# A change to a kernel

A Trainium2 kernel in Tile. Each change is traced through the code before it is run; then its result is given, and at the end why.

## The inputs

From the reference program:

~~~python
D_MODEL = 1024
BATCH = 1
SEQ = 512
DEPTH = 1
HEAD_DIM = 64
N_MOBA_HEADS = 6
N_SB_HEADS = 6
N_MEM_HEADS = 4
MOBA_WIDTH = N_MOBA_HEADS * HEAD_DIM
SB_WIDTH = N_SB_HEADS * HEAD_DIM
MEM_WIDTH = N_MEM_HEADS * HEAD_DIM
N_MEM = 256
MOBA_BLOCK = 256
MOBA_TOPK = 3
MOBA_QCHUNK = 64
SB_QBLOCK = 128
N_BUCKETS = 32
MAX_DISTANCE = 128
N_GROUPS = 4
EXPERTS_PER_GROUP = 8
N_EXPERTS = N_GROUPS * EXPERTS_PER_GROUP
EXPERT_TOPK = 2
D_EXPERT = 512
MOE_BLOCK = 256
N_BRANCH = 3
PROJ_WIDTH = 3 * MOBA_WIDTH + 3 * SB_WIDTH + MEM_WIDTH + N_BRANCH * D_MODEL
DEEPNORM_ALPHA = (2.0 * DEPTH) ** 0.25
DEEPNORM_BETA = (8.0 * DEPTH) ** -0.25
LN_EPS = 1e-5
NEG = -1e30
kernel_name = "hybrid_moba_stickbreak_memxattn_hiermoe_deepnorm"
_drawn_inputs = setup_inputs
def setup_inputs(seed: int = 0) -> dict:
    key = jax.random.key(seed)
    ks = jax.random.split(key, 20)
    f32 = jnp.float32
    L, D = DEPTH, D_MODEL
    def nrm(k, shape, scale):
        return jax.random.normal(k, shape, f32) * scale
    return {
        "x": nrm(ks[0], (BATCH, SEQ, D), 1.0),
        "mem": nrm(ks[1], (BATCH, N_MEM, D), 1.0),
        "w_in": nrm(ks[2], (L, D, PROJ_WIDTH), D ** -0.5),
        "w_mem_kv": nrm(ks[3], (L, D, 2 * MEM_WIDTH), D ** -0.5),
        "rel_bias": nrm(ks[4], (N_BUCKETS, N_MOBA_HEADS), 0.5),
        "w_br_moba": nrm(ks[5], (L, MOBA_WIDTH, D), MOBA_WIDTH ** -0.5),
        "w_br_sb": nrm(ks[6], (L, SB_WIDTH, D), SB_WIDTH ** -0.5),
        "w_br_mem": nrm(ks[7], (L, MEM_WIDTH, D), MEM_WIDTH ** -0.5),
        "w_out": nrm(ks[8], (L, D, D), D ** -0.5 * DEEPNORM_BETA),
        "ln1_g": 1.0 + nrm(ks[9], (L, D), 0.02),
        "ln1_b": nrm(ks[10], (L, D), 0.02),
        "w_router_group": nrm(ks[11], (L, D, N_GROUPS), D ** -0.5),
        "b_router_group": nrm(ks[12], (L, N_GROUPS), 0.01),
        "w_router_expert": nrm(ks[13], (L, D, N_EXPERTS), D ** -0.5),
        "b_router_expert": nrm(ks[14], (L, N_EXPERTS), 0.01),
        "w_gate": nrm(ks[15], (L, N_EXPERTS, D, D_EXPERT), D ** -0.5),
        "w_up": nrm(ks[16], (L, N_EXPERTS, D, D_EXPERT), D ** -0.5),
        "w_down": nrm(ks[17], (L, N_EXPERTS, D_EXPERT, D), D_EXPERT ** -0.5 * DEEPNORM_BETA),
        "ln2_g": 1.0 + nrm(ks[18], (L, D), 0.02),
        "ln2_b": nrm(ks[19], (L, D), 0.02),
    }
def setup_inputs(seed=0):
    import zlib
    import numpy as np
    out = dict(_drawn_inputs(seed))
    spreads = {}
    factors = {'b_router_group': 7.592, 'b_router_expert': 7.561, 'ln2_g': 2.913, 'ln2_b': 2.842}
    for name, (base, spread) in spreads.items():
        noise = np.random.default_rng([zlib.crc32(name.encode()), seed]).standard_normal(out[name].shape)
        drawn = base * np.exp(spread * noise) if base else spread * noise
        out[name] = __import__('jax').numpy.asarray(drawn.astype(out[name].dtype))
    for name, factor in factors.items():
        out[name] = (out[name] * factor).astype(out[name].dtype)
    return out
~~~

## The kernel

This version passes the check below. Parts that the changes do not touch are left out, as marked.

~~~python
import math
from contextlib import ExitStack
import numpy as np
import concourse.bass as bass
import concourse.tile as tile
from concourse import mybir
from concourse._compat import with_exitstack
from concourse.masks import make_identity
F32 = mybir.dt.float32
F32R = mybir.dt.float32r
BF16 = mybir.dt.bfloat16
I32 = mybir.dt.int32
U32 = mybir.dt.uint32
AF = mybir.ActivationFunctionType
ALU = mybir.AluOpType
AX = mybir.AxisListType
PSUM = bass.MemoryType.PSUM
DRAM = bass.MemoryType.DRAM
P = 128
S = 512
D = 1024
KT = D // P
TT = S // P
NE = 32
FE = 512
ALPHA = 2.0 ** 0.25
EPS = 1e-5
NEG = -1e30
N_EARLY = 7
WB, LOOK = 2, 1
F_M, F_A, F_B = 3.9, 3.9, 3.9
H = (slice(0, 64), slice(64, 128))
RA, RB, RC, RD = 6, 4, 4, 2
HALF = 2048
MIDP = 8
CW = 184
BIG = 8192.0
SHARED = ((1, 0), (1, 1), (2, 0), (2, 1))
XTB = 2
HTB = 1
FIRST = (2, 1)
OUT = ((0, 0), (0, 1), (1, 0), (1, 1), (2, 0), (3, 0), (2, 1), (3, 1))
ORDER = "G0 G1 T0 G2 L0 T1 G30 L1 R0 G31 A0 T2 L2 T3 R1 L3 R2 A1 R3 A2 A3"
@with_exitstack
def layer(ctx, tc, xT, xn, memT, w_qk, w_v, w_mk, w_mv, w_g, w_o, rb, oh, ln, wr, br,
          we, cst, out):
    nc = tc.nc
    ve, sc, pe, gp = nc.vector, nc.scalar, nc.tensor, nc.gpsimd
    def pool(name, bufs=1, space=None, side=None, waits=None):
        kw = dict(name=name, bufs=bufs)
        if waits is not None:
            kw["reuse_waits"] = waits
        if space is not None:
            kw["space"] = space
        if side is not None:
            kw["side"] = side
        return tc.tile_pool(**kw)
    cpool = ctx.enter_context(pool("const"))
    ident = cpool.tile([P, P], F32, name="ident")
    make_identity(nc, ident)
    sc.preload_act_table_set("natural_log_exp_and_others")
    def after(ins, first):
        tc.add_manual_dep(ins.ins, first.ins.name, mybir.DependencyInfo(mybir.DependencyClass.NoSync, mybir.DependencyReason.DATA),
                          reason="order")
    ostk = ctx.enter_context(ExitStack())
    wstk = ctx.enter_context(ExitStack())
    xstk = ctx.enter_context(ExitStack())
    pstk = ctx.enter_context(ExitStack())
    ps = pstk.enter_context(pool("ps1", space=PSUM))
    yp = wstk.enter_context(pool("yp"))
    gpool = wstk.enter_context(pool("gates"))
    wp = wstk.enter_context(pool("wp"))
    xp = xstk.enter_context(pool("xp"))
    astk = ExitStack()
    xh = xp.tile([P, KT, S], F32R, name="xh")
    xl = xp.tile([P, KT, S], F32R, name="xl")
    yh = yp.tile([P, KT, S], F32R, name="yh")
    yl = yp.tile([P, KT, S], F32R, name="yl")
    vm = xp.tile([P, 2, 256], F32, name="vm")
    km = [[xp.tile([P, 256], F32R, name=f"km{i}{j}") for j in range(2)] for i in range(2)]
    identb = cpool.tile([P, P], BF16, name="identb")
    ve.tensor_copy(identb, ident)
    maskb = cpool.tile([P, P], BF16, name="maskb")
    def split(dst_h, dst_l, src, eng=None):
        if eng is ve:
            ve.tensor_copy(dst_h, src)
        else:
            sc.copy(dst_h, src)
        (gp if eng is gp else ve).tensor_tensor(out=dst_l, in0=src, in1=dst_h.bitcast(F32), op=ALU.subtract)
    def bank(tag):
        return ps.tile([P, 512], F32, name=tag, tag=tag, bufs={"pj": 3, "z": 4, "y": 1}[tag])
    def wload(src, cols=1024, keep=None, parts=1):
        raw = wp.tile([P, 1024], F32, name="wraw", tag="wraw", bufs=3)
        if keep is not None:
            h, l = (keep.tile([P, 1024], F32R, name=f"wo{i}", tag=f"wo{i}", bufs=4) for i in "hl")
        else:
            h = wp.tile([P, 1024], F32R, name="wh", tag="wh", bufs=WB)
            l = wp.tile([P, 1024], F32R, name="wl", tag="wl", bufs=WB)
        for i in range(parts):
            r = slice(i * cols // parts, (i + 1) * cols // parts)
            jobs.last = nc.sync.dma_start(raw[:, r], src[:, r])
            split(h[:, r], l[:, r], raw[:, r], None if keep is None else gp)
        return h, l
    def mm3(o, pairs, start=True, stop=True):
        n = len(pairs)
        for i, (lh, ll, rh, rl) in enumerate(pairs):
            pe.matmul(o, lh, rh, start=start and i == 0, stop=False)
            pe.matmul(o, ll, rh, start=False, stop=False)
            pe.matmul(o, lh, rl, start=False, stop=stop and i == n - 1)
    class Jobs:
        def __init__(self):
            self.jobs, self.pos, self.gen, self.loaded = [], 0, None, {}
        def add(self, name, src, body, cols=1024):
            self.jobs.append((name, src, cols, body))
        def load(self, i, parts=1):
            if i < len(self.jobs) and i not in self.loaded:
                self.loaded[i] = wload(self.jobs[i][1], self.jobs[i][2], parts=parts)
# ... lines 118 to 130 left out
        def fill(self, us):
            while us > 0:
                c = self.step()
                if c is None:
                    return
                us -= c
        def finish(self, name):
            last = max(i for i, j in enumerate(self.jobs) if j[0] == name)
            while self.pos <= last:
                self.step()
    jobs = Jobs()
    def proj_T(rhs_h, rhs_l, n, done):
        def body(w):
            o = bank("pj")
            for k in range(0, KT, 2):
                mm3(o[:, :n], [(w[0][:, j * P:(j + 1) * P], w[1][:, j * P:(j + 1) * P], rhs_h[:, j, :], rhs_l[:, j, :])
                               for j in (k, k + 1)], start=k == 0, stop=k == KT - 2)
                yield 6 * max(n, 256) / 512 * 0.216
            done(o)
        return body
    def put_q(res):
        def done(o):
            for a in range(2):
                qh = ap.tile([P, S], F32R, name="qh", tag="qh", bufs=4)
                ql = ap.tile([P, S], F32R, name="ql", tag="ql", bufs=4)
                own, oth = H[a], H[1 - a]
                sc.mul(qh[own], o[own], 0.125)
                ve.scalar_tensor_tensor(out=ql[own], in0=o[own], scalar=0.125, in1=qh[own].bitcast(F32),
                                        op0=ALU.mult, op1=ALU.subtract)
                ve.tensor_copy(qh[oth], qh[own].bitcast(F32))
                ve.tensor_copy(ql[oth], ql[own].bitcast(F32))
                res.append((qh, ql))
        return done
    def put_k(res, n=S, dst=None):
        def done(o):
            for a in range(2):
                kk = ap.tile([P, S], F32R, name="kk", tag="kk", bufs=4) if dst is None else dst[a]
                sc.copy(kk[H[a], :n], o[H[a], :n])
                res.append(kk)
            for a in range(2):
                own, oth = H[a], H[1 - a]
                ve.tensor_tensor(out=res[a][oth, :n], in0=o[own, :n], in1=res[a][own, :n].bitcast(F32), op=ALU.subtract)
        return done
# ... lines 174 to 176 left out
            def body(w):
                for t in (2 * s, 2 * s + 1):
                    if c == 0:
                        acc[t] = bank("pj")
                    mm3(acc[t][:, :384],
                        [(xh[:, 2 * c + j, t * P:(t + 1) * P], xl[:, 2 * c + j, t * P:(t + 1) * P],
                          w[0][:, j * 384:(j + 1) * 384], w[1][:, j * 384:(j + 1) * 384]) for j in range(2)],
                        start=c == 0, stop=c == 3)
                    if c == 3:
                        sc.copy(v[:, t, :], acc[t][:, :384])
                    yield 0.98
# ... lines 188 to 191 left out
    def put_y(i, yps):
        sc.copy(yh[:, i, :], yps)
        ve.tensor_tensor(out=yl[:, i, :], in0=yps, in1=yh[:, i, :].bitcast(F32), op=ALU.subtract)
    last_exp = [None]
    class Soft:
        def __init__(self, q, k, v, vcol, ytile, i, bias):
            self.q, self.k, self.v, self.vcol, self.ytile, self.i, self.bias = q, k, v, vcol, ytile, i, bias
            self.w = 256 if bias is None else (i + 1) * P
        def scores(self):
# ... lines 201 to 203 left out
            for a in range(2):
# ... lines 205 to 207 left out
                s_ = ap.tile([P, S], F32, name="s_", tag="s_", bufs=4)
                st = ap.tile([P, 4], F32, name="st", tag="st", bufs=6)
# ... lines 210 to 218 left out
        def turn(self):
            w = self.w
            self.pT = []
            for a in range(2):
                tp = bank("z")
                for j in range(w // P):
                    pe.transpose(tp[:, j * P:(j + 1) * P], self.p[a][:, j * P:(j + 1) * P], ident)
                pT = ap.tile([P, 512], F32, name="pT", tag="pT", bufs=6)
                sc.copy(pT[:, :w], tp[:, :w])
                self.pT.append(pT)
        def values(self):
            i, n = self.i, self.w // P
            if i == 0:
                ycur[0] = bank("y")
            for j in range(n):
                for a in range(2):
                    pe.matmul(ycur[0][H[a], i * P:(i + 1) * P], self.v[:, j, self.vcol + a * 64:self.vcol + a * 64 + 64],
                              self.pT[a][:, j * P:(j + 1) * P], start=j == 0, stop=j == n - 1)
            if i == TT - 1:
                put_y(self.ytile, ycur[0])
    ycur = [None]
    pipe = []
    def advance(unit, us):
        pipe.insert(0, unit)
        if unit is not None:
            unit.scores()
        if len(pipe) > 1 and pipe[1] is not None:
            pipe[1].turn()
        if len(pipe) > 2:
            u = pipe.pop()
            if u is not None:
                u.values()
        jobs.fill(us)
    class Stick(Soft):
        def scores(self):
# ... lines 254 to 256 left out
            for a in range(2):
# ... lines 258 to 261 left out
                keep = ap.tile([P, S], F32, name="keep", tag="keep", bufs=3)
                s_ = ap.tile([P, S], F32, name="s_", tag="s_", bufs=4)
# ... lines 264 to 271 left out
    mh = mp.tile([P, KT, 256], F32R, name="mh")
    ml = mp.tile([P, KT, 256], F32R, name="ml")
    accm = {}
    def mem_v(c):
        def body(w):
            for t in range(2):
                if c == 0:
                    accm[t] = bank("pj")
                mm3(accm[t][:, :256], [(mh[:, 4 * c + j, t * P:(t + 1) * P], ml[:, 4 * c + j, t * P:(t + 1) * P],
                                        w[0][:, j * 256:(j + 1) * 256], w[1][:, j * 256:(j + 1) * 256])
                                       for j in range(4)], start=c == 0, stop=c == 1)
                if c == 1:
                    sc.copy(vm[:, t, :], accm[t][:, :256])
                yield 1.3
        return body
# ... lines 287 to 293 left out
    for c in range(2):
        raw = mp.tile([P, 1024], F32, name="mraw", tag="mraw", bufs=2)
# ... lines 296 to 304 left out
    for k2 in range(4):
        if k2 == 2:
            jobs.load(4)
        raw = mp.tile([P, 1024], F32, name="xraw", tag="xraw", bufs=4)
# ... lines 309 to 312 left out
    tmpt = mp.tile([P, P], F32, name="tmpt")
# ... lines 314 to 319 left out
    zero = ap.tile([P, S], F32, name="zero")
    ve.memset(zero, 0.0)
    va = ap.tile([P, TT, 384], F32, name="va")
    vb = ap.tile([P, TT, 384], F32, name="vb")
    gts = {}
    def add_gate(n):
        def done(o):
            t = gpool.tile([P, S], F32, name="gt", tag="gt", bufs=N_EARLY)
            after(sc.activation(out=t, in_=o, func=AF.Sigmoid), last_exp[0])
            gts[n] = t
        jobs.add(f"g{n}", w_g[n // 3 * 4 + n % 3], proj_T(xh, xl, S, done))
# ... lines 331 to 343 left out
    def bias():
        ve.memset(rbt[32:33, :], 1.0)
        sc.dma_start(rbt[0:32, :], rb)
        sc.dma_start(oht, oh)
        pb = bank("z")
        pe.matmul(pb[0:6, 0:384], rbt, oht, start=True, stop=True)
        ve.tensor_copy(vrow, pb[0:6, 0:384])
        sc.dma_start(scr, vrow)
        sc.dma_start(bh[:, :, 0:256], bass.AP(scr.tensor, scr.offset, [[1, P], [384, 6], [1, 256]]))
        sc.dma_start(far, scr[:, 382:383].rearrange("h c -> c h").to_broadcast([P, 6]))
        gp.tensor_copy(bh[:, :, 256:512], far.unsqueeze(2).to_broadcast([P, 6, 256]))
    bstk = ExitStack()
    biasp = bstk.enter_context(pool("bias", side="right"))
    bh = biasp.tile([P, 6, S], F32, name="bh")
    dp = bstk.enter_context(pool("dscr", space=DRAM))
    rbt = biasp.tile([33, 6], F32, name="rbt")
    oht = biasp.tile([33, 384], F32, name="oht")
    vrow = biasp.tile([6, 384], F32, name="vrow")
    far = biasp.tile([P, 6], F32, name="far")
    scr = dp.tile([6, 384], F32, name="scr")
# ... lines 364 to 387 left out
    x1 = x1pool.tile([P, TT, D], F32, name="x1")
    ring2 = ctx.enter_context(pool("ring2", bufs=RB, side="right", waits="tile"))
    op = ostk.enter_context(pool("outp", side="right"))
    mpool = ostk.enter_context(pool("merged", side="right"))
# ... lines 392 to 394 left out
    def add_branch(ct):
        def body(w):
            acc = gpool.tile([P, S], F32, name="macc", tag="macc", bufs=1)
            tmp = gpool.tile([P, S], F32, name="mtmp", tag="mtmp", bufs=1)
# ... lines 399 to 410 left out
            mg[ct] = (p.tile([P, S], F32R, name="mgh", tag="mgh", bufs=2),
                      p.tile([P, S], F32R, name="mgl", tag="mgl", bufs=2))
# ... lines 413 to 445 left out
    def ring():
        k = nring[0] % (RA + RB + RC + RD)
        nring[0] += 1
        if k < RB:
            return ring2.tile([P, HALF], F32, name="r2", tag="r2")
        if k < RA + RB:
            return ring1.tile([P, HALF], F32, name="r1", tag="r1")
        if k < RA + RB + RC:
            return ring3.tile([P, HALF], F32, name="r3", tag="r3")
        return ring4.tile([P, HALF], F32, name="r4", tag="r4")
    def fetch(e, j, c, t=None):
        t = ring() if t is None else t
        if isinstance(e, int):
            cuts = (0, HALF // 2, HALF) if (e, j, c) == (NE - 1, 2, 1) else (0, HALF)
            for a, b in zip(cuts, cuts[1:]):
                after(nc.sync.dma_start(t[:, a:b], we[e, j, :, c * HALF + a:c * HALF + b]), lastw[0])
        else:
            nc.sync.dma_start(t, we[bass.ds(e, 1), j].rearrange("o p f -> p (o f)")[:, c * HALF:(c + 1) * HALF])
        return t
    pieces = {}
    def weights(e, j, c):
        if (e, j, c) not in pieces:
            ahead(1)
        return pieces.pop((e, j, c))
    def pieces_of(p):
        return [(e, j, c) for j in range(3) for c in range(2) for e in (2 * p, 2 * p + 1)]
    todo = [x for p in range(16) for x in pieces_of(p)]
    todo[4:15] = todo[4:6] + todo[8:15] + todo[6:8]
    taken = [0]
    def ahead(n, ts=()):
        for i in range(n):
            e, j, c = todo[taken[0]]
            taken[0] += 1
            pieces[e, j, c] = fetch(e, j, c, ts[i] if i < len(ts) else None)
    lnb = op.tile([P, 2, D], F32, name="lnb")
    wrt = op.tile([P, KT * 40], F32, name="wrt")
    cs2 = op.tile([P, 160], F32, name="cs2")
    brt = op.tile([P, 40], F32, name="brt")
# ... lines 484 to 494 left out
    jobs.finish("g23")
    jobs.load(len(jobs.jobs) - 1)
    xstk.close()
    wo2[0] = ostk.enter_context(pool("wo2", side="right", waits="tile"))
    wo = [wload(w_o[k], keep=wo2[0]) for k in (4, 5, 6, 7)]
    jobs.finish("br7")
    lastw[0] = jobs.last
    pstk.close()
    ps = ctx.enter_context(pool("ps2", space=PSUM, waits="tile"))
    def bank3(tag):
        return ps.tile([P, 512], F32, name=tag, tag=tag, bufs={"gu": 2, "dn": 2, "xgp": 1, "ht": 1, "cb": 2}[tag])
    half = cpool.tile([P, 1], F32, name="half")
    ve.memset(half, -0.5)
    rw = op.tile([P, TT, 96], F32, name="rw")
    sm = op.tile([P, TT, 8], F32, name="sm")
    def norm(t, sm, gb, sp):
        v, x = sm[:, t, :], x1[:, t, :]
        ve.tensor_scalar(out=v[:, 2:3], in0=v[:, 0:1], scalar1=v[:, 1:2], scalar2=-1.0 / D, op0=ALU.add, op1=ALU.mult)
        sq = sp.tile([P, D], BF16, name="sq", tag="sq", bufs=1)
        sc.activation(out=sq, in_=x, func=AF.Square, bias=v[:, 2:3], accum_out=v[:, 3:4])
        ve.tensor_scalar(out=v[:, 4:5], in0=v[:, 3:4], scalar1=1.0 / D, scalar2=EPS, op0=ALU.mult, op1=ALU.add)
        gp.tensor_tensor(out=v[:, 5:6], in0=v[:, 4:5], in1=half, op=ALU.pow)
# ... lines 517 to 524 left out
    wstk.close()
    ring1 = ctx.enter_context(pool("ring1", bufs=RA, waits="tile"))
    xbp = ctx.enter_context(pool("xb", waits="tile"))
    rpool = ctx.enter_context(pool("rout", waits="tile"))
    gpool2 = ctx.enter_context(pool("slots", waits="tile"))
    cs = rpool.tile([P, CW], F32, name="cs")
    nc.sync.dma_start(cs, cst[:, 0:CW])
    nc.sync.dma_start(cs2, cst[:, CW:CW + 160])
    t = xbp.tile([P, 3 * HALF], F32, name="xb", tag="xb")
    ahead(3, [t[:, i * HALF:(i + 1) * HALF] for i in range(3)])
    ahead(RA)
    i128 = cs[:, 0:128]
    i128b = rpool.tile([P, P], BF16, name="i128b")
    ve.tensor_copy(i128b, i128)
    tok1, npair, lim, tile0 = cs[:, 128:132], cs[:, 132:148], cs[:, 148:180], cs[:, 180:184]
    trib = rpool.tile([P, P], BF16, name="trib")
    oneb = rpool.tile([P, P], BF16, name="oneb")
    ve.tensor_copy(trib, cs2[:, 0:128])
    ve.memset(oneb, 1.0)
    e64b = rpool.tile([P, NE], BF16, name="e64b")
    ve.tensor_copy(e64b, cs2[:, 128:160])
    gmx = rpool.tile([P, TT, 16, 3], F32, name="gmx")
    d0 = rpool.tile([P, TT, 2, 16], F32, name="d0")
    ab = rpool.tile([P, TT, NE], BF16, name="ab")
    wk = rpool.tile([P, TT, 2, 2], F32, name="wk")
    oh2 = rpool.tile([P, TT, 2, NE], F32, name="oh2")
    dst = rpool.tile([P, TT, 2], F32, name="dst")
    i32 = i128[:, 0:NE]
    def turn_x(t):
        xts = []
        for c in range(2):
            tp = bank3("gu")
            xt = op.tile([P, 4, P], F32, name="xt", tag="xt", bufs=XTB)
            for j in range(4):
                k = 4 * c + j
                pe.transpose(tp[:, j * P:(j + 1) * P], x1[:, t, k * P:(k + 1) * P], ident)
            sc.copy(xt.rearrange("p k t -> p (k t)"), tp)
            xts.append(xt)
        return xts
    def route(t, xts):
        lp = bank3("cb")[:, 0:40]
        for k in range(KT):
            pe.matmul(lp, xts[k // 4][:, k % 4, :], wrt[:, k * 40:(k + 1) * 40], start=k == 0, stop=k == KT - 1)
        w = rw[:, t, :]
        ix = op.tile([P, 16], U32, name="ix", tag="ix", bufs=2)
        lg, lm, mg, m8, pen = w[:, 0:40], w[:, 40:72], w[:, 72:80], w[:, 80:88], w[:, 88:92]
        a0, a1 = oh2[:, t, 0, :], oh2[:, t, 1, :]
        ve.tensor_tensor(out=lg, in0=lp, in1=brt, op=ALU.add)
        ve.max(mg, lg[:, 0:8])
        ve.max_index(ix[:, 0:8], mg, lg[:, 0:8])
        ve.tensor_scalar(out=pen, in0=i128[:, 0:4], scalar1=ix[:, 0:1], scalar2=NEG, op0=ALU.not_equal, op1=ALU.mult)
        ve.tensor_tensor(out=lm.rearrange("p (g e) -> p g e", e=8), in0=lg[:, 8:40].rearrange("p (g e) -> p g e", e=8),
                         in1=pen.unsqueeze(2).to_broadcast([P, 4, 8]), op=ALU.add)
        ve.max(m8, lm)
        ve.max_index(ix[:, 8:16], m8, lm)
        ve.tensor_scalar(out=a0, in0=i32, scalar1=ix[:, 8:9], scalar2=None, op0=ALU.is_equal)
        ve.scalar_tensor_tensor(out=ab[:, t, :], in0=i32, scalar=ix[:, 9:10], in1=a0, op0=ALU.is_equal, op1=ALU.add)
        ve.tensor_scalar(out=a1, in0=i32, scalar1=ix[:, 9:10], scalar2=None, op0=ALU.is_equal)
    def rank(t):
# ... lines 584 to 591 left out
        ve.tensor_tensor(out=c2, in0=cp, in1=lim, op=ALU.is_gt)
        ve.scalar_tensor_tensor(out=c2, in0=c2, scalar=BIG, in1=cp, op0=ALU.mult, op1=ALU.add)
        junk = op.tile([P, NE], F32, name="junk", tag="junk", bufs=1)
        for j, a in enumerate((a0, a1)):
            ve.scalar_tensor_tensor(out=junk, in0=a, scalar=1.0, in1=c2, op0=ALU.mult, op1=ALU.mult,
                                    accum_out=dst[:, t, j:j + 1])
# ... lines 598 to 601 left out
    def settle():
        lg, mg, m8 = rw[:, :, 0:4], rw[:, :, 72:80], rw[:, :, 80:88]
        q = op.tile([P, TT, 8], F32, name="rq")
        ve.tensor_tensor(out=q[:, :, 0:4], in0=lg, in1=mg[:, :, 0:1].to_broadcast([P, TT, 4]), op=ALU.subtract)
        ve.tensor_tensor(out=q[:, :, 4], in0=m8[:, :, 1], in1=m8[:, :, 0], op=ALU.subtract)
        last_act[0] = sc.activation(out=q[:, :, 0:5], in_=q[:, :, 0:5], func=AF.Exp)
        ve.tensor_reduce(out=q[:, :, 5], in_=q[:, :, 0:4], axis=AX.X, op=ALU.add)
        ve.scalar_tensor_tensor(out=q[:, :, 5], in0=q[:, :, 4], scalar=1.0, in1=q[:, :, 5], op0=ALU.add, op1=ALU.mult)
        ve.reciprocal(out=wk[:, :, 0, 0], in_=q[:, :, 5])
        ve.tensor_tensor(out=wk[:, :, 1, 0], in0=wk[:, :, 0, 0], in1=q[:, :, 4], op=ALU.mult)
        g2 = op.tile([P, 2 * TT, 2, NE], F32, name="g2", tag="sq", bufs=1)[:, 0:TT]
        ve.tensor_tensor(out=g2.rearrange("p t j e -> p (t j) e"), in0=oh2.rearrange("p t j e -> p (t j) e"),
                         in1=wk.rearrange("p t j c -> p (t j) c")[:, :, 0:1].to_broadcast([P, 2 * TT, NE]), op=ALU.mult)
        ve.tensor_tensor(out=gmx[:, :, :, 0:2], in0=g2[:, :, 0, :].rearrange("p t (a b) -> p t a b", b=2),
                         in1=g2[:, :, 1, :].rearrange("p t (a b) -> p t a b", b=2), op=ALU.add)
        ve.tensor_tensor(out=d0.rearrange("p t j a -> p (t j) a"),
                         in0=dst.rearrange("p t j -> p (t j)").unsqueeze(2).to_broadcast([P, 2 * TT, 16]),
                         in1=npair.unsqueeze(1).to_broadcast([P, 2 * TT, 16]), op=ALU.add)
    class Pair:
        def __init__(self, p):
            self.p, self.y_h, self.y_l = p, [None, None], [None, None]
        def start(self):
            if self.p < 2:
                self.sel = gpool2.tile([P, TT, P], F32, name="sel", tag="sel", bufs=2)
            else:
                self.sel = gpool2.tile([P, 2 * TT, P], BF16, name="sel", tag="sel", bufs=2)[:, 0:TT, :]
            self.xg = gpool2.tile([P, KT, P], F32, name="xg", tag="xg", bufs=2)
        def select(self, t, d=None):
            if d is None:
                d = (d0[:, t, 0, self.p:self.p + 1], d0[:, t, 1, self.p:self.p + 1])
            i = i128 if self.p < 2 else i128b
            ve.tensor_scalar(out=self.sel[:, t, :], in0=i, scalar1=d[0], scalar2=None, op0=ALU.is_equal)
            ve.scalar_tensor_tensor(out=self.sel[:, t, :], in0=i, scalar=d[1], in1=self.sel[:, t, :],
                                    op0=ALU.is_equal, op1=ALU.add)
        def gather(self, c, bank="xgp"):
            o = bank3(bank)
            for j in range(4):
                k = 4 * c + j
                if self.p < 2:
                    srcs = [(x1[:, t, k * P:(k + 1) * P], self.sel[:, t, :]) for t in range(TT)]
                else:
                    srcs = [(xb[0][:, i, t, k * P:(k + 1) * P], self.sel[:, t, :]) for t in range(TT) for i in range(3)]
                for i, (a, b) in enumerate(srcs):
                    pe.matmul(o[:, j * P:(j + 1) * P], a, b, start=i == 0, stop=i == len(srcs) - 1)
            sc.copy(self.xg[:, 4 * c:4 * c + 4, :], o.rearrange("p (k t) -> p k t", t=P))
        def info(self):
            sp = bank3("ht" if self.p == 0 else "xgp")
            for t in range(TT):
                if self.p < 2:
                    pe.matmul(sp[:, 0:3], self.sel[:, t, :], gmx[:, t, self.p, :], start=t == 0, stop=t == TT - 1)
                else:
                    for i in range(3):
                        pe.matmul(sp[:, 0:3], self.sel[:, t, :], gmb[0][:, i, t, self.p, :], start=t + i == 0,
                                  stop=t + i == TT + 1)
            si = ep.tile([P, 8], F32, name="si", tag="si", bufs=3)
            ve.tensor_copy(si[:, 0:3], sp[:, 0:3])
            ve.tensor_copy(si[H[1], 0:1], sp[H[1], 1:2])
            self.si = si
        def places(self, n=P):
            self.sT = late[0].tile([P, S], F32R, name="sT", tag="sT", bufs=1)
            spot = self.si[0:n, 4:8]
            ve.tensor_tensor(out=spot, in0=self.si[0:n, 2:3].to_broadcast([n, TT]), in1=tile0[0:n], op=ALU.subtract)
            ve.tensor_tensor(out=self.sT[0:n].rearrange("p (t i) -> p t i", i=P), op=ALU.is_equal,
                             in0=spot.unsqueeze(2).to_broadcast([n, TT, P]),
                             in1=i128[0:n].unsqueeze(1).to_broadcast([n, TT, P]))
        def room(self, c, dt=F32R):
            if dt is F32R:
                self.y_h[c] = late[0].tile([P, 512], F32R, name=f"y_h{c}", tag=f"y_h{c}", bufs=1)
            self.y_l[c] = late[0].tile([P, 512], dt, name=f"y_l{c}", tag=f"y_l{c}", bufs=1)
        def finish(self, c, o):
            if self.y_h[c] is None:
                sc.copy(self.y_l[c], o)
            else:
                split(self.y_h[c], self.y_l[c], o)
        def combine(self, ts, cs=(0, 1), sums=None, banks=("cb", "cb"), n=P):
            for t in ts:
                for c in cs:
                    o = bank3(banks[c])
                    r = slice(c * 512, (c + 1) * 512)
                    sT = self.sT[0:n, t * P:(t + 1) * P]
                    if self.y_h[c] is None:
                        pe.matmul(o, sT.bitcast(F32), self.y_l[c][0:n], start=True, stop=True)
                    else:
                        pe.matmul(o, sT, self.y_h[c][0:n], start=True, stop=False)
                        pe.matmul(o, sT, self.y_l[c][0:n], start=False, stop=True)
                    if sums is None:
                        ve.tensor_tensor(out=x1[:, t, r], in0=x1[:, t, r], in1=o, op=ALU.add)
                    else:
                        ve.scalar_tensor_tensor(out=x1[:, t, r], in0=x1[:, t, r], scalar=1.0, in1=o, op0=ALU.mult,
                                                op1=ALU.add, accum_out=sums[:, t, c:c + 1])
    xb = [None]
    def split3(c):
        r = slice(c * 512, (c + 1) * 512)
        for t in range(TT):
            d = late[0].tile([P, 512], F32, name="r3", tag=("sT", "sq")[t % 2], bufs=1)
            b = [xb[0][:, i, t, r] for i in range(3)]
            sc.copy(b[0], x1[:, t, r])
            ve.tensor_tensor(out=d, in0=x1[:, t, r], in1=b[0], op=ALU.subtract)
            sc.copy(b[1], d)
            ve.tensor_tensor(out=b[2], in0=d, in1=b[1], op=ALU.subtract)
    def split_gates():
        gmb[0] = g = late[0].tile([P, 3, TT, 16, 3], BF16, name="gmb")
        f = lambda a: a.rearrange("p t a c -> p (t a c)")
        r = late[0].tile([P, TT * 48], F32, name="gr", tag="sq", bufs=1)
        ve.tensor_copy(f(g[:, 0]), f(gmx))
        ve.tensor_tensor(out=r, in0=f(gmx), in1=f(g[:, 0]), op=ALU.subtract)
        ve.tensor_copy(f(g[:, 1]), r)
        ve.tensor_tensor(out=f(g[:, 2]), in0=r, in1=f(g[:, 1]), op=ALU.subtract)
    late, gmb = [None], [None]
    pairs = [Pair(p) for p in range(16)]
    pairs[0].start()
    first = []
    def project(t, cols=(0, 1)):
        ts = slice(t * P, (t + 1) * P)
        os_ = [bank3("dn") for c in cols]
        for ks in (range(3), range(3, 4)):
            for c, o in zip(cols, os_):
# ... lines 719 to 721 left out
        for c, o in zip(cols, os_):
            r = slice(c * 512, (c + 1) * 512)
            ve.scalar_tensor_tensor(out=x1[:, t, r], in0=x1[:, t, r], scalar=1.0, in1=o, op0=ALU.mult, op1=ALU.add,
                                    accum_out=sm[:, t, c:c + 1])
        if 1 in cols:
            norm(t, sm, lnb, op)
    def gather0(t):
        for k in range(KT):
            pe.matmul(first[k // 4][:, k % 4 * P:k % 4 * P + P], x1[:, t, k * P:(k + 1) * P], pairs[0].sel[:, t, :],
                      start=t == 0 and k % 4 == 0, stop=t == TT - 1, skip_group_check=True)
    def place(t):
        rank(t)
        pairs[0].select(t, (dst[:, t, 0:1], dst[:, t, 1:2]))
    with tc.manual_schedule(engines={mybir.EngineType.PE}):
        xt_ = {}
        for step in ORDER.split():
            t = int(step[1])
            if step[0] == "G":
# ... lines 740 to 754 left out
    def overflow_table():
        ov = late[0].tile([P, 8, NE], F32, name="ov", tag="ov", bufs=1)
        ove = late[0].tile([1, 20], F32, name="ove")
        ovi = late[0].tile([1, 20], I32, name="ovi")
        dv = late[0].tile([P, TT, 2], F32, name="dv")
        over.extend((ovi, dv))
        ovt = late[0].tile([1, 16, NE], F32, name="ovt", tag="sT", bufs=1)
        cp = bank3("ht")[:, 0:NE]
        for t in range(TT):
            pe.matmul(cp, oneb, ab[:, t, :], start=t == 0, stop=t == TT - 1)
        cnt, nb, inc, exc = (ov[:, i, :] for i in range(4))
        ve.tensor_copy(cnt, cp)
        ve.tensor_scalar(out=nb, in0=cnt, scalar1=64.5, scalar2=None, op0=ALU.is_gt)
# ... lines 768 to 770 left out
        ve.tensor_tensor_scan(out=inc, data0=ov[:, 4, :], data1=nb, initial=0.0, op0=ALU.mult, op1=ALU.add)
        ve.tensor_tensor(out=exc, in0=inc, in1=nb, op=ALU.subtract)
        ve.tensor_tensor(out=ovt, in0=ov[0:1, 2:3, :].to_broadcast([1, 16, NE]),
                         in1=i128[0:1, 0:16].unsqueeze(2).to_broadcast([1, 16, NE]), op=ALU.is_le)
        ve.tensor_reduce(out=ove[:, 0:16], in_=ovt, axis=AX.X, op=ALU.add)
        ve.tensor_scalar(out=ove[:, 0:16], in0=ove[:, 0:16], scalar1=float(NE - 1), scalar2=None, op0=ALU.min)
# ... lines 777 to 779 left out
        for t in range(TT):
            for j in range(2):
                ve.scalar_tensor_tensor(out=ov[:, 6, :], in0=oh2[:, t, j, :], scalar=1.0, in1=lim,
                                        op0=ALU.mult, op1=ALU.mult, accum_out=ov[:, 5, 16 + 2 * t + j:17 + 2 * t + j])
        ve.tensor_tensor(out=rf, in0=dst.rearrange("p a b -> p (a b)"), in1=base, op=ALU.subtract)
        ve.tensor_scalar(out=hi, in0=rf, scalar1=0.5 * BIG, scalar2=-BIG, op0=ALU.is_gt, op1=ALU.mult)
        ve.scalar_tensor_tensor(out=rf, in0=rf, scalar=63.5, in1=hi, op0=ALU.add, op1=ALU.add)
        ve.tensor_scalar(out=hi, in0=rf, scalar1=63.5, scalar2=None, op0=ALU.is_gt)
# ... lines 788 to 793 left out
        ve.tensor_scalar(out=low, in0=base, scalar1=64.0, scalar2=-64.0, op0=ALU.mult, op1=ALU.add)
        ve.tensor_tensor(out=low, in0=low, in1=rf, op=ALU.add)
        ve.tensor_scalar(out=hi, in0=hi, scalar1=0.5, scalar2=-8192.0, op0=ALU.is_lt, op1=ALU.mult)
        ve.tensor_tensor(out=dv.rearrange("p a b -> p (a b)"), in0=low, in1=hi, op=ALU.add)
    ostk.close()
    ring3 = ctx.enter_context(pool("ring3", bufs=RC, waits="tile"))
    ep = ctx.enter_context(pool("ep", side="right", waits="tile"))
    ring4 = ctx.enter_context(pool("ring4", bufs=RD, side="right", waits="tile"))
    once = ExitStack()
    oncep = once.enter_context(pool("once", side="right", waits="tile"))
    t = oncep.tile([P, 2 * HALF], F32, name="once")
    ahead(2, [t[:, 0:HALF], t[:, HALF:]])
    ahead(RC + RD)
    after(sc.preload_act_table(AF.Silu), last_act[0])
    def fold(dst, src):
        a, b = H
        lo = ep.tile([P, 512], F32, name="lo", tag="lo", bufs=1)
        sc.copy(lo[a], src[b])
        dst = lo if dst is None else dst
        ve.tensor_tensor(out=dst[a], in0=src[a], in1=lo[a], op=ALU.add)
        return dst
    def colmm(o, n, lhs, rhs):
        for k in range(n):
            pe.matmul(o[H[k % 2]], lhs(k), rhs(k), start=k < 2, stop=k >= n - 2)
    def row(tag, dt=F32):
        return ep.tile([64, 512], dt, name=tag, tag=tag, bufs=1)
    def up(p, j):
        o = bank3("gu")
        for k in range(KT):
            for q in range(2):
                if k % 4 == 0:
                    w = held[q] = weights(2 * p + q, j, k // 4)
                pe.matmul(o[H[q]], pairs[p].xg[:, k, H[q]], held[q][:, k % 4 * 512:k % 4 * 512 + 512],
                          start=k == 0, stop=k == KT - 1)
        return o
    def hidden(p, g, u):
        gs = ep.tile([P, 512], F32, name="g", tag="g", bufs=1)
        hs = ep.tile([P, 512], F32, name="u", tag="u", bufs=1)
        sc.activation(out=gs, in_=g, func=AF.Silu)
        ve.scalar_tensor_tensor(out=hs, in0=u, scalar=pairs[p].si[:, 0:1], in1=gs, op0=ALU.mult, op1=ALU.mult)
        return hs
    def turn(u, n=P):
        hp = bank3("ht")
        for k in range(4):
            pe.transpose(hp[:, k * n:(k + 1) * n], u[:, k * P:(k + 1) * P], ident[0:n, 0:n])
        hT = late[0].tile([P, 4, P], F32, name="hT", tag="hT", bufs=1)
        sc.copy(hT[:, :, 0:n], hp[:, 0:4 * n].rearrange("p (k t) -> p k t", t=n))
        return hT
    def down(p, hT, c):
        pair = pairs[p]
        pair.room(c, F32 if p == 15 and c == 1 else F32R)
        o = bank3("dn")
        w = [weights(2 * p + q, 2, c) for q in range(2)]
        for k in range(4):
            for q in range(2):
                pe.matmul(o[H[q]], hT[:, k, H[q]], w[q][:, k * 512:(k + 1) * 512], start=k == 0, stop=k == 3)
        pair.finish(c, o)
    sm2 = rpool.tile([P, TT, 8], F32, name="sm2")
    held, lnb2 = [None, None], []
    def pair_step(p):
        g = up(p, 0)
        if p > 0:
            pairs[p - 1].combine((0,))
            pairs[p - 1].combine((1,), banks=("dn", "dn"))
        u = up(p, 1)
        hs = hidden(p, g, u)
        if p == 0:
            once.close()
            late[0] = ctx.enter_context(pool("late", side="right", waits="tile"))
            split_gates()
        else:
            pairs[p - 1].combine((2,))
            pairs[p - 1].combine((3,), banks=("dn", "dn"))
        if p < 15:
            pairs[p + 1].gather(0)
        hT = turn(hs)
        if p < 15:
            pairs[p + 1].gather(1, "cb")
            pairs[p + 1].info()
        for c in range(2):
            down(p, hT, c)
        if p == 0:
            xb[0] = xbp.tile([P, 3, TT, D], BF16, name="xb", tag="xb")
            split3(0)
            split3(1)
            for t in range(TT):
                sc.mul(x1[:, t, :], x1[:, t, :], ALPHA)
        if p == 1:
            overflow_table()
        if p != MIDP:
            pairs[p].places()
        if p == 15:
            lnt = ring().rearrange("p (a b) -> p a b", b=D)
            lnb2.append(lnt)
            for i in range(2):
                nc.sync.dma_start(lnt[:, i, :], ln[2 + i:3 + i, :].to_broadcast([P, D]))
    def last_sums(c):
        for t in range(TT):
            v, r = sm2[:, t, :], slice(c * 512, (c + 1) * 512)
            pairs[15].combine((t,), (c,), sm2, (("cb", "cb", "xgp", "ht")[t], ("gu", "gu", "cb", "cb")[t]))
            sq = late[0].tile([P, 512], BF16, name="sq2", tag="sq", bufs=1)
            sc.activation(out=sq, in_=x1[:, t, r], func=AF.Square, bias=v[:, 0:1], scale=-0.5 * D,
                          accum_out=v[:, 3 + c:4 + c])
    def last_norm(gb):
        def inner(t, halves=(0, 1)):
            for i in halves:
                h = slice(i * 512, (i + 1) * 512)
                ve.scalar_tensor_tensor(out=x1[:, t, h], in0=x1[:, t, h], scalar=sm2[:, t, 5:6], in1=gb[:, 0, h],
                                        op0=ALU.add, op1=ALU.mult)
        def outer(t, halves=(0, 1)):
            for i in halves:
                h = slice(i * 512, (i + 1) * 512)
                x, rs = x1[:, t, h], sm2[:, t, 7:8]
                if (t, i) in SHARED:
                    sc.mul(x, x, rs)
                    gp.tensor_tensor(out=x, in0=x, in1=gb[:, 1, h], op=ALU.add)
                else:
                    ve.scalar_tensor_tensor(out=x, in0=x, scalar=rs, in1=gb[:, 1, h], op0=ALU.mult, op1=ALU.add)
        def variance():
            v = [sm2[:, :, i] for i in range(8)]
            ve.scalar_tensor_tensor(out=v[3], in0=v[3], scalar=EPS * D ** 3 / 4.0, in1=v[4], op0=ALU.add, op1=ALU.add)
            ve.scalar_tensor_tensor(out=v[3], in0=v[3], scalar=4.0 / D ** 3, in1=v[6], op0=ALU.mult, op1=ALU.subtract)
            gp.tensor_tensor(out=v[7], in0=v[3], in1=half.to_broadcast([P, TT]), op=ALU.pow)
        m, d = sm2[:, :, 5], sm2[:, :, 6]
        ve.tensor_tensor(out=m, in0=sm2[:, :, 0], in1=sm2[:, :, 1], op=ALU.add)
        ve.tensor_scalar(out=m, in0=m, scalar1=-1.0 / D, scalar2=None, op0=ALU.mult)
        ve.scalar_tensor_tensor(out=d, in0=sm2[:, :, 0], scalar=2.0 / D, in1=m, op0=ALU.mult, op1=ALU.add)
        ve.tensor_tensor(out=d, in0=d, in1=d, op=ALU.mult)
# ... lines 922 to 933 left out
        for t, i in OUT:
            h = slice(i * 512, (i + 1) * 512)
            nc.sync.dma_start(out[t * P:(t + 1) * P, h], x1[:, t, h])
    def choose(p):
        pairs[p].start()
        for t in range(TT):
            pairs[p].select(t)
    def steps(ps):
        for p in ps:
            if p + 1 < 16:
                choose(p + 1)
            pair_step(p)
    with tc.manual_schedule(engines={mybir.EngineType.PE}):
        pairs[0].info()
        steps(range(MIDP + 1))
    ahead(RA + RB + RC + RD - 2)
    ovi, dv = over
    nov = nc.values_load(ovi[0:1, 16:17], min_val=0, max_val=16)
    with tc.For_i(0, nov, 1) as i:
        e = nc.sync.value_load(ovi[0:1, bass.ds(i, 1)], min_val=0, max_val=NE - 1)
        pair = Pair(0)
        sel = gpool2.tile([P, 2, TT, 64], F32, name="sel_o", tag="sel", bufs=2)
        selb = gpool2.tile([P, 4 * TT, 64], BF16, name="selb_o", tag="sel", bufs=2)[:, 0:TT, :]
        for t in range(TT):
            for j in range(2):
                ve.tensor_scalar(out=sel[:, j, t, :], in0=i128[:, 0:64], scalar1=dv[:, t, j:j + 1], scalar2=None,
                                 op0=ALU.is_equal)
        ve.tensor_tensor(out=selb, in0=sel[:, 0], in1=sel[:, 1], op=ALU.add)
        ve.tensor_scalar(out=dv, in0=dv, scalar1=-64.0, scalar2=None, op0=ALU.add)
        sp = bank3("ht")
        for t in range(TT):
            for j in range(2):
                pe.matmul(sp[0:64, 0:2], sel[:, j, t, :], wk[:, t, j, :], start=t + j == 0, stop=t + j == TT)
        pair.si = ep.tile([P, 8], F32, name="si", tag="si", bufs=3)
        ve.tensor_copy(pair.si[0:64, 0:1], sp[0:64, 0:1])
        ve.tensor_copy(pair.si[0:64, 2:3], sp[0:64, 1:2])
        pair.xg = gpool2.tile([P, KT, P], F32, name="xg", tag="xg", bufs=2)
        o = bank3("xgp")
        for k in range(KT):
            for t in range(TT):
                for j in range(3):
                    pe.matmul(o[:, k * 64:(k + 1) * 64], xb[0][:, j, t, k * P:(k + 1) * P], selb[:, t, :],
                              start=t + j == 0, stop=t + j == TT + 1)
        sc.copy(pair.xg[:, :, 0:64], o.rearrange("p (k t) -> p k t", t=64))
        room = [ring(), ring()]
        def up1(j, t):
            w = [fetch(e, j, c, room[c]) for c in range(2)]
            o = bank3("gu")
            colmm(o, KT, lambda k: pair.xg[:, k, 0:64], lambda k: w[k // 4][:, k % 4 * 512:k % 4 * 512 + 512])
            return fold(t, o)
        g = up1(0, row("g"))
        u = up1(1, late[0].tile([64, 512], F32, name="uo", tag="sq", bufs=1))
        sc.activation(out=g, in_=g, func=AF.Silu)
        ve.scalar_tensor_tensor(out=u, in0=u, scalar=pair.si[0:64, 0:1], in1=g, op0=ALU.mult, op1=ALU.mult)
        hT = turn(u, 64)
        pair.places(64)
        for c in range(2):
            w = fetch(e, 2, c, room[c])
            o = bank3("dn")
            colmm(o, 4, lambda k: hT[:, k, 0:64], lambda k: w[:, k * 512:(k + 1) * 512])
            y = fold(None, o)
            pair.y_h[c] = ep.tile([P, 512], F32R, name="y_ho", tag="g", bufs=1)
            pair.y_l[c] = late[0].tile([P, 512], F32R, name="y_lo", tag="sq", bufs=1)
            split(pair.y_h[c][0:64], pair.y_l[c][0:64], y[0:64])
            pair.combine(range(TT), (c,), n=64)
    with tc.manual_schedule(engines={mybir.EngineType.PE}):
        pairs[MIDP].places()
        steps(range(MIDP + 1, 16))
    with tc.manual_schedule(engines={mybir.EngineType.PE, mybir.EngineType.DVE, mybir.EngineType.Activation, mybir.EngineType.Pool,
                                     mybir.EngineType.SP}):
# ... lines 1004 to 1006 left out
_ORDER = ["xT", "xn", "memT", "w_qk", "w_v", "w_mk", "w_mv", "w_g", "w_o", "rb", "oh", "ln", "wr", "br", "we", "cst"]
# ... lines 1008 to 1011 left out
    def kp(a):
        return a.reshape(8,128,-1).transpose(1,0,2)
# ... lines 1014 to 1067 left out
def kernel(**inputs):
# ... lines 1069 to 1075 left out
    for name in _ORDER:
        a = laid[name]
        arrays[f"in_{name}_dram"] = a
        args.append(nc.dram_tensor(f"in_{name}_dram", a.shape, _mybir.dt.from_np(a.dtype), kind="ExternalInput").ap())
    args.append(nc.dram_tensor("out_0_dram", (S, D), F32, kind="ExternalOutput").ap())
# ... lines 1081 to 1085 left out
~~~

## The check

Each version is built for the chip and then run in the instruction-level simulator with its race detector on. The run must end, and the outputs must be finite and agree with the reference within bounds. A version can fail by a data race, a semaphore race, a deadlock, NaN or inf, wrong values, a read of memory that it has not written, or a refusal by the build. The simulator fills memory that was never written with NaN and refuses most reads of bytes that still belong to an earlier tile. Tile gives a tile its slot at its first write; tiles of one tag take their slots in the order in which the code first writes them, while other ready work may be reordered; a deadlock over slots is found when the kernel is built.

## Change 1, to the kernel above

~~~diff
--- before.py
+++ after.py
@@ -30,9 +30,9 @@
 WB, LOOK = 2, 1
 F_M, F_A, F_B = 3.9, 3.9, 3.9
 H = (slice(0, 64), slice(64, 128))
-RA, RB, RC, RD = 6, 4, 4, 2
+RA, RB, RC, RD = 5, 4, 3, 1
 HALF = 2048
-MIDP = 8
+MIDP = 7
 CW = 184
 BIG = 8192.0
 SHARED = ((1, 0), (1, 1), (2, 0), (2, 1))
@@ -530,13 +530,16 @@
     cs = rpool.tile([P, CW], F32, name="cs")
     nc.sync.dma_start(cs, cst[:, 0:CW])
     nc.sync.dma_start(cs2, cst[:, CW:CW + 160])
-    t = xbp.tile([P, 3 * HALF], F32, name="xb", tag="xb")
-    ahead(3, [t[:, i * HALF:(i + 1) * HALF] for i in range(3)])
+    t = xbp.tile([P, 4 * HALF], F32, name="xb", tag="xb")
+    ahead(4, [t[:, i * HALF:(i + 1) * HALF] for i in range(4)])
     ahead(RA)
     i128 = cs[:, 0:128]
     i128b = rpool.tile([P, P], BF16, name="i128b")
     ve.tensor_copy(i128b, i128)
     tok1, npair, lim, tile0 = cs[:, 128:132], cs[:, 132:148], cs[:, 148:180], cs[:, 180:184]
+    i256 = rpool.tile([P, 256], F32, name="i256")
+    ve.tensor_copy(i256[:, 0:P], i128)
+    ve.tensor_scalar(out=i256[:, P:2 * P], in0=i128, scalar1=float(P), scalar2=None, op0=ALU.add)
     trib = rpool.tile([P, P], BF16, name="trib")
     oneb = rpool.tile([P, P], BF16, name="oneb")
     ve.tensor_copy(trib, cs2[:, 0:128])
@@ -623,9 +626,11 @@
         def start(self):
             if self.p < 2:
                 self.sel = gpool2.tile([P, TT, P], F32, name="sel", tag="sel", bufs=2)
+                self.xg = (gpool2.tile([P, KT, P], F32, name="xg0", tag="xg0", bufs=1) if self.p == 0 else
+                           quadp[0].tile([P, KT, 2 * P], F32, name="xg", tag="xg", bufs=2)[:, :, 0:P])
             else:
                 self.sel = gpool2.tile([P, 2 * TT, P], BF16, name="sel", tag="sel", bufs=2)[:, 0:TT, :]
-            self.xg = gpool2.tile([P, KT, P], F32, name="xg", tag="xg", bufs=2)
+                self.xg = quads[self.p // 2].xg[:, :, self.p % 2 * P:self.p % 2 * P + P]
         def select(self, t, d=None):
             if d is None:
                 d = (d0[:, t, 0, self.p:self.p + 1], d0[:, t, 1, self.p:self.p + 1])
@@ -637,10 +642,7 @@
             o = bank3(bank)
             for j in range(4):
                 k = 4 * c + j
-                if self.p < 2:
-                    srcs = [(x1[:, t, k * P:(k + 1) * P], self.sel[:, t, :]) for t in range(TT)]
-                else:
-                    srcs = [(xb[0][:, i, t, k * P:(k + 1) * P], self.sel[:, t, :]) for t in range(TT) for i in range(3)]
+                srcs = [(x1[:, t, k * P:(k + 1) * P], self.sel[:, t, :]) for t in range(TT)]
                 for i, (a, b) in enumerate(srcs):
                     pe.matmul(o[:, j * P:(j + 1) * P], a, b, start=i == 0, stop=i == len(srcs) - 1)
             sc.copy(self.xg[:, 4 * c:4 * c + 4, :], o.rearrange("p (k t) -> p k t", t=P))
@@ -690,15 +692,31 @@
                         ve.scalar_tensor_tensor(out=x1[:, t, r], in0=x1[:, t, r], scalar=1.0, in1=o, op0=ALU.mult,
                                                 op1=ALU.add, accum_out=sums[:, t, c:c + 1])
     xb = [None]
-    def split3(c):
+    def split2(c):
         r = slice(c * 512, (c + 1) * 512)
         for t in range(TT):
-            d = late[0].tile([P, 512], F32, name="r3", tag=("sT", "sq")[t % 2], bufs=1)
-            b = [xb[0][:, i, t, r] for i in range(3)]
-            sc.copy(b[0], x1[:, t, r])
-            ve.tensor_tensor(out=d, in0=x1[:, t, r], in1=b[0], op=ALU.subtract)
-            sc.copy(b[1], d)
-            ve.tensor_tensor(out=b[2], in0=d, in1=b[1], op=ALU.subtract)
+            split(xb[0][:, 0, t, r], xb[0][:, 1, t, r], x1[:, t, r])
+    class Quad:
+        def __init__(self, m):
+            self.m = m
+        def start(self):
+            self.sel = quadp[0].tile([P, TT, 2 * P], F32R, name="selq", tag="selq", bufs=1)
+            self.xg = quadp[0].tile([P, KT, 2 * P], F32, name="xg", tag="xg", bufs=2)
+            for t in range(TT):
+                d = [d0[:, t, j, 2 * self.m:2 * self.m + 1] for j in range(2)]
+                ve.tensor_scalar(out=self.sel[:, t, :], in0=i256, scalar1=d[0], scalar2=None, op0=ALU.is_equal)
+                ve.scalar_tensor_tensor(out=self.sel[:, t, :], in0=i256, scalar=d[1], in1=self.sel[:, t, :].bitcast(F32),
+                                        op0=ALU.is_equal, op1=ALU.add)
+        def gather(self, i, bank):
+            o = bank3(bank)
+            for j in range(2):
+                k = 2 * i + j
+                for t in range(TT):
+                    for part in range(2):
+                        pe.matmul(o[:, j * 256:(j + 1) * 256], xb[0][:, part, t, k * P:(k + 1) * P], self.sel[:, t, :],
+                                  start=t + part == 0, stop=t + part == TT)
+            sc.copy(self.xg[:, 2 * i:2 * i + 2, :], o.rearrange("p (k t) -> p k t", t=256))
+    quadp, quads = [], [Quad(m) for m in range(8)]
     def split_gates():
         gmb[0] = g = late[0].tile([P, 3, TT, 16, 3], BF16, name="gmb")
         f = lambda a: a.rearrange("p t a c -> p (t a c)")
@@ -797,6 +815,7 @@
         ve.tensor_tensor(out=dv.rearrange("p a b -> p (a b)"), in0=low, in1=hi, op=ALU.add)
     ostk.close()
     ring3 = ctx.enter_context(pool("ring3", bufs=RC, waits="tile"))
+    quadp.append(ctx.enter_context(pool("quad", waits="tile")))
     ep = ctx.enter_context(pool("ep", side="right", waits="tile"))
     ring4 = ctx.enter_context(pool("ring4", bufs=RD, side="right", waits="tile"))
     once = ExitStack()
@@ -807,7 +826,7 @@
     after(sc.preload_act_table(AF.Silu), last_act[0])
     def fold(dst, src):
         a, b = H
-        lo = ep.tile([P, 512], F32, name="lo", tag="lo", bufs=1)
+        lo = ep.tile([P, 512], F32, name="lo", tag="u", bufs=1)
         sc.copy(lo[a], src[b])
         dst = lo if dst is None else dst
         ve.tensor_tensor(out=dst[a], in0=src[a], in1=lo[a], op=ALU.add)
@@ -864,18 +883,26 @@
         else:
             pairs[p - 1].combine((2,))
             pairs[p - 1].combine((3,), banks=("dn", "dn"))
+        units = []
+        if p == 0:
+            units = [(pairs[1], 0), (pairs[1], 1)]
+        elif p < 14:
+            units = [(quads[p // 2 + 1], i) for i in (range(4) if p == 1 else range(2) if p % 2 == 0 else range(2, 4))]
+        n = (len(units) + 1) // 2
+        for i, (of, u) in enumerate(units):
+            if i == n:
+                hT = turn(hs)
+            of.gather(u, ("xgp", "cb")[i % 2])
+        if p >= 14:
+            hT = turn(hs)
         if p < 15:
-            pairs[p + 1].gather(0)
-        hT = turn(hs)
-        if p < 15:
-            pairs[p + 1].gather(1, "cb")
             pairs[p + 1].info()
         for c in range(2):
             down(p, hT, c)
         if p == 0:
-            xb[0] = xbp.tile([P, 3, TT, D], BF16, name="xb", tag="xb")
-            split3(0)
-            split3(1)
+            xb[0] = xbp.tile([P, 2, TT, D], F32R, name="xb", tag="xb")
+            split2(0)
+            split2(1)
             for t in range(TT):
                 sc.mul(x1[:, t, :], x1[:, t, :], ALPHA)
         if p == 1:
@@ -940,6 +967,8 @@
             pairs[p].select(t)
     def steps(ps):
         for p in ps:
+            if p == 1 or p in range(2, 14, 2):
+                quads[p // 2 + 1].start()
             if p + 1 < 16:
                 choose(p + 1)
             pair_step(p)
@@ -953,7 +982,7 @@
         e = nc.sync.value_load(ovi[0:1, bass.ds(i, 1)], min_val=0, max_val=NE - 1)
         pair = Pair(0)
         sel = gpool2.tile([P, 2, TT, 64], F32, name="sel_o", tag="sel", bufs=2)
-        selb = gpool2.tile([P, 4 * TT, 64], BF16, name="selb_o", tag="sel", bufs=2)[:, 0:TT, :]
+        selb = quadp[0].tile([P, TT, 64], F32R, name="selb_o", tag="selq", bufs=1)
         for t in range(TT):
             for j in range(2):
                 ve.tensor_scalar(out=sel[:, j, t, :], in0=i128[:, 0:64], scalar1=dv[:, t, j:j + 1], scalar2=None,
@@ -967,13 +996,13 @@
         pair.si = ep.tile([P, 8], F32, name="si", tag="si", bufs=3)
         ve.tensor_copy(pair.si[0:64, 0:1], sp[0:64, 0:1])
         ve.tensor_copy(pair.si[0:64, 2:3], sp[0:64, 1:2])
-        pair.xg = gpool2.tile([P, KT, P], F32, name="xg", tag="xg", bufs=2)
+        pair.xg = gpool2.tile([P, KT, P], F32, name="xg0", tag="xg0", bufs=1)
         o = bank3("xgp")
         for k in range(KT):
             for t in range(TT):
-                for j in range(3):
+                for j in range(2):
                     pe.matmul(o[:, k * 64:(k + 1) * 64], xb[0][:, j, t, k * P:(k + 1) * P], selb[:, t, :],
-                              start=t + j == 0, stop=t + j == TT + 1)
+                              start=t + j == 0, stop=t + j == TT)
         sc.copy(pair.xg[:, :, 0:64], o.rearrange("p (k t) -> p k t", t=64))
         room = [ring(), ring()]
         def up1(j, t):
~~~

### Trace

1. The hunks, in order.
 - Constants: `RA, RB, RC, RD = 5, 4, 3, 1` and `MIDP = 7`. Touched: ring1, ring3 and ring4, the ring index, the overflow loop's position.
 - `xb` prefetch tile grows to `4 * HALF` with `ahead(4, ...)`. New `i256` in `rpool`.
 - `Pair.start`: pair 0 takes `xg0` (bufs 1). Pair 1 takes half of a `quadp` tile, tag `xg`. Later pairs view `quads[p // 2].xg`.
 - `Pair.gather`: only the F32 `x1` sources remain.
 - `split3` becomes `split2` (F32R high and low). New `Quad`, tags `selq` (1) and `xg` (2).
 - New pool `quad` after `ring3`, on the left side. `lo` in `fold` moves to tag `u`.
 - `pair_step`: gathers come from a `units` list. `xb[0]` is `[P, 2, TT, D]` F32R.
 - `steps`: starts quads. Loop: `selb` in `selq`, `xg0`, two parts instead of three.

2. Ring arithmetic. `ring()` now counts modulo 13: k 0..3 is ring2, 4..8 ring1, 9..11 ring3, 12 ring4. The initial ring2 load sits in left-out lines; four pieces are taken from the constant `RB`. Then come four pieces in `xb`, five in ring1, two in `once`, and `ahead(RC + RD)` = 4, with k = 9, 10, 11, 12. That makes 19 prefetched pieces.
 After `todo[4:15] = todo[4:6] + todo[8:15] + todo[6:8]`, positions 4..7 hold originals 4, 5, 8, 9; positions 8..12 hold 10..14; positions 13, 14 hold 6, 7. Does `once` still hold what is finished at `once.close()`? 4+4+5 = 13, so it holds originals 6 and 7, which are (0,1,1) and (1,1,1). They are read by `up(0, 1)`, before the close.

3. Does `xb`'s first tile end before the second is written? It holds (0,1,0), (1,1,0), (0,2,0), (1,2,0). The last two are read in `down(0, hT, 0)`. `xb[0] = xbp.tile(...)` and `split2` follow both `down` calls, and nothing before them reads `xb[0]`. Sizes are 4·2048·4 = 32768 bytes and 2·4·1024·4 = 32768 bytes, so the tag keeps one size.

4. Does `pieces.pop` ever miss? All of the first 15 permuted positions lie inside the 19 prefetched ones. From piece 19 on, `ahead(1)` follows `pieces_of`, ordered j, c, e, and `up` and `down` read in that order. Piece 19 has k = 13 % 13 = 0, the slot of piece 0, read in `up(0, 0)`. Piece 25 has k = 6, whose slot held original 12, the first of pair 1; piece 25 is first wanted in pair 2. The distance is 13 and at most two or three pieces are held at once, so no slot wait points forward.

5. Around the loop. Pairs 0..7 use 96 pieces, so nring = 13 + 77 = 90. `ahead(11)` fetches pieces 96..106 with k = 12, 0, 1, ... 9. `room` takes k = 101 % 13 = 10 and then 11, two different slots of ring3. Pieces 96..106 keep the other eleven, so no live piece is displaced. Piece 107 then gets k = 12, the slot of piece 96, which pair 8 reads first. At pair 15, `lnt = ring()` still gets 2048 floats.

6. Quad schedule by hand. Step 0: units are `pairs[1]` 0 and 1, from `x1`, before `sc.mul(x1..., ALPHA)`. Step 1: `quads[1].start()`, then `choose(2)` reads `quads[1].xg`, already set; four units fill all eight k. Step 2 starts `quads[2]`, units 0 and 1; step 3 does 2 and 3. Step 6 starts `quads[4]`, and step 7 finishes it and runs `choose(8)`. Step 12 starts `quads[7]`, step 13 finishes it. Step 14 has no units, but `hT = turn(hs)` runs under `p >= 14` and `pairs[15].info()` still runs. The loop variable `u` shadows the PSUM tile `u` only after `hidden` has used it.

7. Slots of `xg` (2): pair 1, quad 1, quad 2, quad 3 in write order. Quad 2's first write, in step 2, needs pair 1's tile free; its last reader is `up(1, 1)`. Quad 3 in step 4 needs quad 1's, last read in `up(3, 1)`. Quad 5 in step 8 needs quad 3's, done in step 7. `selq` (1): quad 2's masks wait for quad 1's step-1 gathers, and quad 3's for step 3. All waits point backwards in the PE order.

8. Is a quad half gathered when the loop takes `selq`? With `MIDP = 7` the loop stands after step 7, where units 2 and 3 of quad 4 have read it. Quad 5 starts in step 8. `xg0` is held only by pair 0, finished long before. `si` has three slots: pair 7, pair 8 and the loop's. Pair 7's places come after the loop through `pairs[MIDP].places()`, before `pairs[7].combine` in step 8.

9. `fold` with tag `u`. In the loop, `hs` of pair 7 has been read by `turn`. `g` is `row("g")` and the loop's `u` is in `late` tag `sq`, so `lo` collides with neither. For the down part `y` is `lo` itself; `split` reads `y[0:64]` into `g` and `sq`, not `u`. The second c waits for that split, which is earlier in the code.

10. Indices. `i256` is `i128` followed by `i128 + 128`. `Quad` compares it with `d0[..., 2m]`, built as `dst + npair`. Whether `npair` steps by -128 is in left-out constants; the 64 rows per expert in each pair fit that step, which sends pair 2m+1 to columns 128..255. Overflow tokens carry `BIG` = 8192 over at most about 2048, hence a value beyond 255 even for late pairs. The views `self.p % 2 * P` match.

11. Matmul legality and flags. The operands are both F32R: `xb[0]` written by `sc.copy` and a subtract into F32R, masks by vector ops with F32R output, and in-place reads use `.bitcast(F32)`. The output is 256 columns twice, 2048 bytes, one bank. `start=t + part == 0` holds only for (0,0), `stop=t + part == TT` only for (3,1). The second group's start clears bits but not data, as the Trainium skill's PSUM page states, and the first group is already complete. The loop's `t + j == TT` is likewise (3,1).

12. Precision: two F32R parts against a 0/1 mask replace three BF16 parts. The same high/low scheme carries `xh`, `xl` and `y_h`, `y_l`, and routing has already been decided from `x1`, so no choice can flip.

13. Space in bytes per partition.
 - Left: ring1 -8192, xb +8192, i256 +1024, slots -4096 (two 4096 to one), ring3 -8192, quad +2·8192+4096 = 20480. Net +9216.
 - Right: `lo` -2048, ring4 -8192. Net -10240.
 - Together -1024. Before `ostk.close()` the left is -3072 with an unchanged right side. Neither peak rises.

14. PSUM use: gathers alternate `xgp` and `cb`. Step 1 orders xgp, cb, `turn` on ht, xgp, cb, then info on xgp. Each bank's earlier tile is emptied by a `sc.copy` or vector add whose inputs precede it on PE, so no cycle forms.

15. Weighing: no fault was found. The riskiest new access is the loop's `selb` in the single `selq` slot; it is closed by `MIDP = 7` together with `range(2, 4)` for odd p, which ends quad 4's reads in step 7. The remaining doubt is the hidden `npair` layout and builder rules for F32R. The forecast is a pass.

Verdict before the run: it passes the check (chance of passing: 87 in 100).

### Result

The version passed the check. It also gave the right result on a Trainium2 chip.

## Why change 1 passed

A near version deadlocked:

~~~text
DeadlockException: Deadlock detected!
Tile selb_o_6062 (needed by I-6040, BassTileLoopBlock from kernel.py::981) is waiting for a slot of tag 'selq' of pool 'quad' (bufs=1); all of that tag's slots are held by selq_5805.
Tile r4_6448 (needed by I-6449, InstDMACopy from kernel.py::461) is waiting for a slot of tag 'r4' (without tag= or offset=, a tile's tag is its name) of pool 'ring4' (bufs=1); all of that tag's slots are held by r4_6006.
Tile r2_6451 (needed by I-6452, InstDMACopy from kernel.py::461) is waiting for a slot of tag 'r2' (without tag= or offset=, a tile's tag is its name) of pool 'ring2' (bufs=4); all of that tag's slots are held by r2_6008, r2_6010, r2_6012, r2_6014.
[cut]
~~~

From that version to this one:

~~~diff
--- before.py
+++ after.py
@@ -33,5 +33,5 @@
 RA, RB, RC, RD = 5, 4, 3, 1
 HALF = 2048
-MIDP = 8
+MIDP = 7
 CW = 184
 BIG = 8192.0
~~~

The single `selq` slot is where this could most easily have broken. The overflow loop takes it for `selb_o`, and `steps` runs every pair up to `MIDP` before the loop.

From quad 2 on, a quad's mask is read over two steps: `range(2) if p % 2 == 0 else range(2, 4)`. With `MIDP = 7` the last step before the loop is odd. It issues units 2 and 3 of quad 4, so the mask is fully read, and quad 5 only starts in step 8.

The near version differs only in `MIDP = 8`. There step 8 runs `quads[5].start()` and gathers units 0 and 1. Units 2 and 3 are written after the loop, in step 9. The loop waits for the slot, and the reads that free the slot stand behind the loop.

The message says so: `selb_o_6062` waits for tag `selq`, `bufs=1`, held by `selq_5805`, which is quad 5's mask, the last `selq` tile written before the loop. The waits on `r4` and `r2` likely follow from it, since the fetches after the loop need slots whose pieces pair 9 has yet to read. The rule comes from the message and the code: a tile keeps its slot until its last access, here a read, and with `bufs=1` that read may not depend on the tile waiting for the slot or be held behind it, be it by a fixed engine order or by the order in which the code first writes the tiles of a tag.

The trace in hindsight. The forecast was right. Step 8 decided it: it asked whether a quad was half gathered when the loop takes `selq`, and closed this with step 7's units 2 and 3 and quad 5's start in step 8. The near version's message confirms that risk. One detail of step 14 is wrong: the `info` tile on `xgp` is emptied by `ve.tensor_copy`, which is neither an `sc.copy` nor a vector add. Its inputs also precede it on PE, so the step's conclusion stands. Recounted and holding: 19 prefetched pieces, nring 90, `room` at k 10 and 11, left +9216, right -10240, `selq` 4096 bytes. Step 2's ring2 load and step 10's `npair` step rested on left-out lines. The result settles both for this input, along with the F32R rules at build and the accuracy of two parts in step 12.

To carry over. When a loop block placed between pipeline steps takes a slot of a `bufs=1` tag, check at that exact step number that every read of the previous holder is written before the loop. Such a previous holder, if its reads span two steps (here an even one and the next odd one) and the later reads are held behind the loop, allows the loop only after the second of the two.
